# A change to a kernel

A Trainium2 kernel in raw Bass. Each change is traced through the code before it is run; then its result is given, and at the end why.

## The inputs

From the reference program:

~~~python
D_MODEL = 1024
BATCH = 1
SEQ = 512
DEPTH = 1
HEAD_DIM = 64
NSA_HEADS = 8
NSA_KV_HEADS = 2
NSA_GROUP = NSA_HEADS // NSA_KV_HEADS
CMP_LEN = 32
CMP_STRIDE = 16
CMP_HID = 128
SLC_LEN = 64
SLC_TOPN = 16
WINDOW = 512
DSA_HEADS = 8
DSA_KV_RANK = 128
IDX_HEADS = 8
IDX_DIM = 64
DSA_TOPK_MAX = 256
N_EXPERTS = 32
MOE_TOPK = 4
D_EXPERT = 1024
SWIGLU_LIMIT = 7.0
SWIGLU_ALPHA = 1.702
REL_BUCKETS = 32
REL_MAX_DIST = 128
N_BIAS_HEADS = NSA_HEADS + DSA_HEADS
Q_BLOCK = 128
MOE_ROW_BLOCK = 128
NORM_EPS = 1e-6
NEG = -1e30
kernel_name = 'hybrid_nsa_dsa_moe_block'
_drawn_inputs = setup_inputs
def setup_inputs(seed: int = 0) -> dict:
    key = jax.random.key(seed)
    ks = jax.random.split(key, 32)
    L, D, dk = DEPTH, D_MODEL, HEAD_DIM
    d_in = sum(_in_widths())
    f32 = jnp.float32
    def nrm(k, shape, scale):
        return jax.random.normal(k, shape, f32) * scale
    def gain(k, n):
        return 1.0 + 0.02 * jax.random.normal(k, (L, n), f32)
    return {
        'x': jax.random.normal(ks[0], (BATCH, SEQ, D), f32),
        'attn_norm': gain(ks[1], D),
        'w_in': nrm(ks[2], (L, D, d_in), D ** -0.5),
        'nsa_q_norm': gain(ks[3], dk),
        'nsa_k_norm': gain(ks[4], dk),
        'cmp_k_pe': nrm(ks[5], (L, CMP_LEN, dk), 0.1),
        'cmp_k_w1': nrm(ks[6], (L, CMP_LEN * dk, CMP_HID), (CMP_LEN * dk) ** -0.5),
        'cmp_k_b1': nrm(ks[7], (L, CMP_HID), 0.01),
        'cmp_k_w2': nrm(ks[8], (L, CMP_HID, dk), CMP_HID ** -0.5),
        'cmp_v_pe': nrm(ks[9], (L, CMP_LEN, dk), 0.1),
        'cmp_v_w1': nrm(ks[10], (L, CMP_LEN * dk, CMP_HID), (CMP_LEN * dk) ** -0.5),
        'cmp_v_b1': nrm(ks[11], (L, CMP_HID), 0.01),
        'cmp_v_w2': nrm(ks[12], (L, CMP_HID, dk), CMP_HID ** -0.5),
        'dsa_kv_norm': gain(ks[13], DSA_KV_RANK),
        'dsa_w_uk': nrm(ks[14], (L, DSA_KV_RANK, dk), DSA_KV_RANK ** -0.5),
        'dsa_w_uv': nrm(ks[15], (L, DSA_KV_RANK, dk), DSA_KV_RANK ** -0.5),
        'dsa_q_norm': gain(ks[16], dk),
        'dsa_k_norm': gain(ks[17], dk),
        'w_branch_a': nrm(ks[18], (L, NSA_HEADS * dk, D), (NSA_HEADS * dk) ** -0.5),
        'w_branch_b': nrm(ks[19], (L, DSA_HEADS * dk, D), (DSA_HEADS * dk) ** -0.5),
        'w_out': nrm(ks[20], (L, D, D), D ** -0.5),
        'rel_bias': nrm(ks[21], (REL_BUCKETS, N_BIAS_HEADS), 0.2),
        'ffn_norm': gain(ks[22], D),
        'w_router': nrm(ks[23], (L, D, N_EXPERTS), D ** -0.5),
        'b_router': nrm(ks[24], (L, N_EXPERTS), 0.01),
        'w_gate_up': nrm(ks[25], (L, N_EXPERTS, D, 2 * D_EXPERT), D ** -0.5),
        'b_gate_up': nrm(ks[26], (L, N_EXPERTS, 2 * D_EXPERT), 0.01),
        'w_down': nrm(ks[27], (L, N_EXPERTS, D_EXPERT, D), D_EXPERT ** -0.5),
        'b_down': nrm(ks[28], (L, N_EXPERTS, D), 0.01),
    }
def setup_inputs(seed=0):
    import zlib
    import numpy as np
    out = dict(_drawn_inputs(seed))
    spreads = {}
    factors = {'nsa_q_norm': 4.773,
     'nsa_k_norm': 4.259,
     'cmp_k_pe': 3.171,
     'cmp_k_b1': 8.0,
     'cmp_v_b1': 24.83,
     'dsa_kv_norm': 3.247,
     'dsa_q_norm': 3.641,
     'dsa_k_norm': 6.757,
     'b_gate_up': 8.0,
     'b_down': 21.638,
     'cmp_v_pe': 2.919,
     'b_router': 2.78}
    for name, (base, spread) in spreads.items():
        noise = np.random.default_rng([zlib.crc32(name.encode()), seed]).standard_normal(out[name].shape)
        drawn = base * np.exp(spread * noise) if base else spread * noise
        out[name] = __import__('jax').numpy.asarray(drawn.astype(out[name].dtype))
    for name, factor in factors.items():
        out[name] = (out[name] * factor).astype(out[name].dtype)
    return out
~~~

## The kernel

This version passes the check below. Parts that the changes do not touch are left out, as marked.

~~~python
import math
import numpy as np
import concourse.bass as bass
from concourse import mybir
F32 = mybir.dt.float32
F32R = mybir.dt.float32r
I32 = mybir.dt.int32
U32 = mybir.dt.uint32
ALU = mybir.AluOpType
ACT = mybir.ActivationFunctionType
AX = mybir.AxisListType
P = 128
S = 512
# ... lines 14 to 17 left out
NH = 8
N_CMP = (S - 32) // 16 + 1
N_BUCKETS = 32
MASKED = -1e30
TAKEN = -3e38
# ... lines 23 to 40 left out
def pre_moe(nc, io, sb, sem, bank, mem):
# ... lines 42 to 49 left out
    top8 = sb("top8", [P, 8], 19.75)
# ... lines 51 to 62 left out
    w1 = sb("w1", [P, 2, 16, P], 0)
# ... lines 64 to 86 left out
    score = [None, sb("score1", [P, 2 * P], 181), sb("score2", [P, 3 * P], 182), sb("score3", [P, 4 * P], 183.5)]
# ... lines 88 to 112 left out
    ik_copied, w1_loaded, c_copied = sem("ik_copied"), sem("w1_loaded"), sem("c_copied")
# ... lines 114 to 118 left out
    aux_made, aux_out = sem("aux_made"), sem("aux_out")
    idx_made, idx_relu, idx_added, causal_cut = sem("idx_made"), sem("idx_relu"), sem("idx_added"), sem("causal_cut")
    windows_made, gains_scaled = sem("windows_made"), sem("gains_scaled")
    sel_masked = sem("sel_masked")
# ... lines 123 to 132 left out
    w_in = io["w_in"][0].rearrange("(c p) n -> p c n", p=P)
    branch = [io[n][0].rearrange("(c p) n -> p c n", p=P) for n in ("w_branch_a", "w_branch_b")]
    w_out = io["w_out"][0].rearrange("(c p) n -> p c n", p=P)
    CKV, IW, IK = 0, P, P + NH
    GROUPS = [[(CKV, 1816, P), (IW, 2520, NH), (IK, 2456, HD)], [(0, 1944, 512)], [(0, 1304, 512)],
              [(0, 0, 512)], [(0, 512, 512)], [(0, 1024, 280)]]
    G_CKV, G_IQ, G_BQ, G_AQ, G_CS, G_W = range(6)
    units = [[(dst, w_in[:, 4 * half:4 * half + 4, src:src + n]) for dst, src, n in g]
             for g in GROUPS for half in range(2)]
    GATE, BRANCH, OUT = "gate", "branch", "out"
    MERGE = []
    for c in range(2):
        for ab in range(2):
            MERGE.append((GATE, ab, c, [len(units), len(units) + 1]))
            col = 2528 + ab * D + c * 512
            units += [[(0, w_in[:, 4 * half:4 * half + 4, col:col + 512])] for half in range(2)]
        for ab in range(2):
            MERGE.append((BRANCH, ab, c, [len(units)]))
            units += [[(0, branch[ab][:, :, c * 512:c * 512 + 512])]]
    for c in range(2):
        MERGE.append((OUT, 0, c, [len(units), len(units) + 1]))
        units += [[(0, w_out[:, 4 * half:4 * half + 4, c * 512:c * 512 + 512])] for half in range(2)]
    N_UNITS = len(units)
    P1_UNITS = 2 * len(GROUPS)
    NG = len(GROUPS)
    group_units = [[2 * g, 2 * g + 1] for g in range(NG)] + [m[3] for m in MERGE]
    steps_before = [sum(len(v) + 3 for v in group_units[:g]) for g in range(len(group_units) + 1)]
    def bank_made(g, t):
        return steps_before[g] + len(group_units[g]) + t
    def unit_used(u):
        g = next(i for i, v in enumerate(group_units) if u in v)
        return steps_before[g + 1] if u == group_units[g][-1] else steps_before[g] + 1
    def unit_loaded(u):
        return 16 * sum(len(units[v]) for v in range(u % 3, u + 1, 3))
    def unit_width(u):
        return max(dst + src.shape[-1] for dst, src in units[u])
    AUX = ["vec0", "vec1", "ik", "ckvT", "kv"] + [f"bias{h}" for h in range(2 * NH)] \
        + [f"bqT{c}" for c in range(4)] + ["ck", "cv"] + [f"aqT{c}" for c in range(4)] \
        + ["hid", "kT0", "kT1", "kcvc", "kT2", "kT3", "kT4", "kcT"]
    def aux(name):
        return bank[:, 6 + AUX.index(name) % 2, :]
    items, batches, groups = [], [], []
    col = 0
    for mixer in ("nsa", "dsa"):
        for qi in range(NT):
            for g4 in range(2):
                g = len(groups)
                first = len(items)
                for kind in (("cmp", "sel", "win") if mixer == "nsa" else ("dsa",)):
                    b = len(batches)
                    n = 1 if kind == "cmp" else 4
                    for h in range(n):
                        width = 4 if kind == "cmp" else 1
                        items.append(dict(kind=kind, qi=qi, g4=g4, h=h, head=4 * g4 + h, batch=b, group=g,
                                          col=col, cols=width, start=h == 0, end=h == n - 1))
                        col += width
                    batches.append(dict(kind=kind, qi=qi, g4=g4, group=g, last=len(items) - 1))
                groups.append(dict(mixer=mixer, qi=qi, g4=g4, last=len(items) - 1,
                                   batches=(batches[-1:] if mixer == "dsa" else batches[-3:])))
    N_ITEMS = len(items)
    NSA_ITEMS = sum(it["kind"] != "dsa" for it in items)
    masks = [n for n, it in enumerate(items) if it["kind"] == "dsa" and it["qi"] > 0]
    def keys(it):
        return 8 * it["qi"] + 7 if it["kind"] == "cmp" else (it["qi"] + 1) * P
    AHEAD = 4
    S_BANKS, PT_BANKS = (0, 1, 2, 5), (3, 4)
    def s_bank(n):
        return bank[:, S_BANKS[n % AHEAD], :]
    def pT_bank(n):
        return bank[:, PT_BANKS[n % 2], :]
    def cview(n):
        it = items[n]
        return logit[n % 5][:, 0:4 * keys(it)].rearrange("p (h k) -> p h k", h=4)
    def sview(n):
        it = items[n]
        return s_bank(n)[:, 0:4 * keys(it)].rearrange("p (h k) -> p h k", h=4)
    def bias_of(it):
        c0 = 384 - it["qi"] * P
        if it["kind"] == "cmp":
            k = keys(it)
            return bias[:, 4 * it["g4"]:4 * it["g4"] + 4, c0 + 31:c0 + 31 + 16 * (k - 1) + 1:16]
# ... lines 214 to 219 stand in the diff
            sp.dma_start(x_in[:, t, :], io["x"][0, t * P:(t + 1) * P, :]).then_inc(x_loaded[t], 16)
# ... lines 221 to 226 stand in the diff
            for dst, src in units[u]:
                sp.dma_start(w_raw[u % 3][:, :, dst:dst + src.shape[-1]], src).then_inc(w_loaded[u % 3], 16)
            if u == P1_UNITS + 3:
                sp.wait_ge(o_lo_out, len(groups))
                sp.dma_start(x2[:], io["x"][0].rearrange("(t p) d -> p t d", p=P)).then_inc(x_reloaded, 16)
    def pool(pl):
        pl.memset(ident[:], 1.0).then_inc(consts_made, 1)
        pl.memset(flip[:], 1.0).then_inc(consts_made, 1)
        pl.memset(row_ok[:], 1.0).then_inc(consts_made, 1)
        pl.wait_ge(consts_made, 3)
        pl.affine_select(out=ident[:], in_=ident[:], compare_op=ALU.is_equal, fill=0.0, base=0,
                         pattern=[[-1, P]], channel_multiplier=1).then_inc(consts_made, 1)
        pl.affine_select(out=flip[:], in_=flip[:], compare_op=ALU.is_equal, fill=0.0, base=1 - P,
                         pattern=[[1, P]], channel_multiplier=1).then_inc(consts_made, 1)
        pl.affine_select(out=row_ok[:], in_=row_ok[:], compare_op=ALU.is_ge, fill=0.0, base=-31,
                         pattern=[[0, 1]], channel_multiplier=1).then_inc(consts_made, 1)
        pl.wait_ge(aux_out, AUX.index("vec1") + 1)
        pl.dma_start(io["vec_dram"], vec[:]).then_inc(vec_stored, 16)
        pl.wait_ge(vec_stored, 16)
        for q in range(4):
            if q >= 2:
                pl.wait_ge(aux_made, AUX.index(f"bias{4 * q - 5}") + 1)
            src = bass.AP(io["vec_dram"].tensor, 4 * q * 5 * P, [[1, P], [5 * P, 4], [1, S]])
            pl.dma_start(hankel[q % 2][:], src).then_inc(hankel_loaded[q % 2], 16)
            if q == 1:
                pl.wait_ge(aux_out, AUX.index("ik") + 1)
                pl.dma_start(ikT[HD:P, :], ikT[0:HD, :]).then_inc(ik_copied, 16)
        for qi in range(1, NT):
            pl.wait_ge(idx_added, qi * NH)
            part = score[qi][:, qi * P:(qi + 1) * P]
            pl.affine_select(out=part, in_=part, compare_op=ALU.is_ge, fill=MASKED, base=0,
                             pattern=[[-1, P]], channel_multiplier=1).then_inc(causal_cut, 1)
        pl.wait_ge(aux_out, AUX.index("cv") + 1)
        for kv in range(2):
# ... lines 261 to 269 stand in the diff
            pl.wait_ge(sel_masked, it["qi"])
            pl.wait_ge(pT_made, n - 4)
            pl.tensor_tensor(logit[n % 5][:, 0:keys(it)], bias_of(it), score[it["qi"]][:], ALU.add)\
                .then_inc(mask_added, 1)
        for n in masks:
            add_mask(n)
    def tensor(te):
        def mm3(out, a, b, first, last):
            te.matmul(out, a[0], b[0], start=first, stop=False)
            te.matmul(out, a[0], b[1], start=False, stop=False)
            return te.matmul(out, a[1], b[0], start=False, stop=last)
        def transpose(out, a):
            n = a.shape[0]
            return te.matmul(out, a, ident[0:n, 0:n], is_transpose=True, start=True, stop=True)
        def transpose_twice(out, a):
            transpose(out[0:HD], a)
            n = a.shape[0]
            return te.matmul(out[HD:P], a, ident[0:n, 0:n], start=True, stop=True)
        def aux_begin(name):
            n = AUX.index(name)
            if n >= 2:
                te.wait_ge(aux_out, n - 1)
            return aux(name)
        def hT(k, lo, n):
            return hT_hi[:, k, lo:lo + n], hT_lo[:, k, lo:lo + n]
        def wt(u, kk, lo, n):
            return w_hi[u % 2][:, kk, lo:lo + n], w_lo[u % 2][:, kk, lo:lo + n]
        te.wait_ge(tab_loaded, 32)
        te.wait_ge(tab_masked, 1)
        te.matmul(aux_begin("vec0")[0:2 * NH, 0:512], tab[:], hot[:, 0:512], start=True, stop=True).then_inc(aux_made, 1)
        te.matmul(aux_begin("vec1")[0:2 * NH, 0:P], tab[:], hot[:, 512:5 * P], start=True, stop=True).then_inc(aux_made, 1)
        te.wait_ge(consts_made, 6)
        for j in range(8):
            t, half = j // 2, j % 2
            te.wait_ge(normed, t + 1)
            if j >= 4:
                te.wait_ge(hT_lo_out, j - 3)
            for c in range(4):
                last = transpose(bank[:, j % 4, c * P:(c + 1) * P], h_rows[:, t, (4 * half + c) * P:(4 * half + c + 1) * P])
            last.then_inc(hT_made, 1)
        te.wait_ge(hT_lo_out, 8)
        def project(g, u):
            half = u % 2
            te.wait_ge(w_lo_made, u + 1)
            extra = {G_CKV: [("ik", IK, HD)], G_CS: [("ck", 0, P), ("cv", P, P)]}.get(g, [])
            for name, lo, n in extra:
                dst = aux_begin(name) if half == 0 else aux(name)
                for kk in range(4):
                    k = 4 * half + kk
                    m = mm3(dst[0:n, :], wt(u, kk, lo, n), hT(k, 0, S), k == 0, k == 7)
                if half == 1:
                    m.then_inc(aux_made, 1)
            for t in range(4):
                if half == 0 and g > 0:
                    te.wait_ge(proj_out, 4 * (g - 1) + t + 1)
                for kk in range(4):
                    k = 4 * half + kk
                    if g == G_IQ:
                        m = mm3(bank[:, t, :], wt(u, kk, t * P, P), hT(k, 0, S), k == 0, k == 7)
                    else:
                        lo, n = {G_CKV: (0, P + NH), G_BQ: (0, 512), G_AQ: (0, 512), G_CS: (256, 256), G_W: (0, 280)}[g]
                        m = mm3(bank[:, t, 0:n], hT(k, t * P, P), wt(u, kk, lo, n), k == 0, k == 7)
                if half == 1 or t == 3:
                    m.then_inc(proj_step, 1)
        def project_group(g):
            project(g, 2 * g)
            project(g, 2 * g + 1)
        def flip_bias(heads):
            for h in heads:
                dst = aux_begin(f"bias{h}")
                te.wait_ge(hankel_loaded[(h // 4) % 2], 16 * (h // 8 + 1))
                te.matmul(dst, flip[:], hankel[(h // 4) % 2][:, h % 4, :], start=True, stop=True).then_inc(aux_made, 1)
        def transpose_q(name, rows):
            for c in range(4):
                dst = aux_begin(f"{name}{c}")
                for t in range(NT):
                    m = transpose(dst[:, t * P:(t + 1) * P], rows[:, t * NH + 2 * c:t * NH + 2 * c + 2, :].rearrange("p h d -> p (h d)"))
                m.then_inc(aux_made, 1)
        project_group(G_CKV)
        project_group(G_IQ)
# ... lines 350 to 353 left out
        m.then_inc(aux_made, 1)
        dst = aux_begin("kv")
        te.wait_ge(small_loaded, SMALL_LOADS * 16)
        te.wait_ge(aux_out, AUX.index("ckvT") + 1)
        for t in range(NT):
            m = te.matmul(dst[:, t * P:(t + 1) * P], ckvT[:, t * P:(t + 1) * P], w_ukv[:], start=True, stop=True)
        m.then_inc(aux_made, 1)
# ... lines 361 to 368 left out
        for n in range(N_RELU):
# ... lines 370 to 379 left out
        te.wait_ge(w1_loaded, 32)
        te.wait_ge(windows_made, 4)
        dst = aux_begin("hid")
        for kv in range(2):
            for c in range(16):
                m = te.matmul(dst[:, 62 * kv:62 * kv + 62], w1[:, kv, c, :], windows[:, kv, c, :],
                              start=c == 0, stop=c == 15)
        m.then_inc(aux_made, 1)
        def transpose_k(j):
# ... lines 389 to 391 left out
            m.then_inc(aux_made, 1)
# ... lines 393 to 396 left out
        for kv in range(2):
            for g in range(2):
                m = te.matmul(dst[0:N_CMP, (2 * kv + g) * HD:(2 * kv + g + 1) * HD], hidT[:, kv, g, :], w2[:, kv, :],
                              start=True, stop=True)
        m.then_inc(aux_made, 1)
# ... lines 402 to 407 left out
        m.then_inc(aux_made, 1)
        te.wait_ge(aux_out, len(AUX))
        te.wait_ge(proj_out, 4 * NG)
        te.wait_ge(idx_relu, N_RELU)
# ... lines 412 to 474 left out
        def merge_group(m_):
# ... lines 476 to 481 left out
            for i, u in enumerate(us):
# ... lines 483 to 510 left out
    def scalar(ac):
        smalls = [
            (bq_gain[:], io["dsa_q_norm"][0].partition_broadcast(P)),
            (aq_gain[:], io["nsa_q_norm"][0].partition_broadcast(P)),
            (ckv_gain[:], io["dsa_kv_norm"][0].partition_broadcast(P)),
            (w_ukv[:, 0:HD], io["dsa_w_uk"][0]), (w_ukv[:, HD:2 * HD], io["dsa_w_uv"][0]),
            (w2[:, 0, :], io["cmp_k_w2"][0]), (w2[:, 1, :], io["cmp_v_w2"][0]),
            (pe[:], io["pe_cols"]), (b1[:], io["b1_cols"]),
            (k_gain[:, 4, :], io["dsa_k_norm"][0].partition_broadcast(P)),
        ] + [(k_gain[:, j, :], io["nsa_k_norm"][0].partition_broadcast(P)) for j in range(4)]
        assert len(smalls) == SMALL_LOADS
        ac.dma_start(tab[0:N_BUCKETS, :], io["rel_bias"]).then_inc(tab_loaded, 16)
        ac.dma_start(hot[:], io["bias_hot"]).then_inc(tab_loaded, 16)
        for dst, src in smalls:
            ac.dma_start(dst, src).then_inc(small_loaded, 16)
        def aux_copy(name, dst, src, func=ACT.Copy, inc=True, **kw):
            ac.wait_ge(aux_made, AUX.index(name) + 1)
# ... lines 528 to 560 left out
        for g in range(NG):
# ... lines 562 to 590 left out
            elif g == G_IQ:
                aux_copy("ckvT", ckvT[:], aux("ckvT"))
                v = aux("kv").rearrange("p (t n) -> p t n", t=NT)
                aux_copy("kv", k_rows[:, :, 4, :], v[:, :, 0:HD], inc=False)
                aux_copy("kv", v_dsa[:], v[:, :, HD:2 * HD])
# ... lines 596 to 603 left out
            elif g == G_AQ:
# ... lines 605 to 609 left out
                ac.wait_ge(aux_made, AUX.index("bqT3") + 1)
                for n in range(N_RELU):
                    w = (n // NH + 2) * P
                    ac.wait_ge(idx_made, n + 1)
                    if n >= 2:
                        ac.wait_ge(idx_added, n - 1)
# ... lines 616 to 626 left out
        for kv in range(2):
            ac.wait_ge(aux_made, AUX.index("hid") + 1)
            i = ac.activation(hidT[:, kv].rearrange("p g j -> p (g j)"), aux("hid")[:, 62 * kv:62 * kv + 62],
                              ACT.Gelu_apprx_tanh, bias=b1[:, kv:kv + 1])
# ... lines 631 to 640 left out
        ac.wait_ge(aux_out, AUX.index("kcvc") + 1)
# ... lines 642 to 648 left out
            ac.wait_ge(pT_made, n + 1)
            if it["start"] and it["batch"] >= 2:
                ac.wait_ge(pv_made, it["batch"] - 1)
            if it["kind"] == "cmp":
                dst, src = pT[it["batch"] % 2][0:keys(it), 0, :, :], pT_bank(n)[0:keys(it), :].rearrange("p (h q) -> p h q", h=4)
            else:
                n_kb = it["qi"] + 1
                dst = pT[it["batch"] % 2][:, 0:n_kb, it["h"], :]
                src = pT_bank(n)[:, 0:n_kb * P].rearrange("p (k q) -> p k q", k=n_kb)
            ac.activation(dst, src, ACT.Copy).then_inc(pT_out, 1)
        for n in range(N_ITEMS + 5):
            if n < N_ITEMS:
                it = items[n]
                ac.wait_ge(logit_made, n + 1)
                if it["kind"] == "cmp":
                    ac.activation(cview(n), cview(n), ACT.Exp).then_inc(exp_made, 1)
                else:
                    v = logit[n % 5][:, 0:keys(it)]
                    c = it["col"]
                    ac.activation(v, v, ACT.Exp, bias=neg_max[:, c:c + 1], scale=-1.0,
                                  accum_out=row_sum[:, c:c + 1]).then_inc(exp_made, 1)
            if 2 <= n < N_ITEMS + 2:
                move_pT(n - 2)
            if n >= 4:
                for g, gr in enumerate(groups):
                    if gr["last"] == n - 4:
                        ac.wait_ge(pv_made, sum(1 for b in batches if b["group"] <= g))
                        ac.activation(*o_view(oT_hi, g), ACT.Copy).then_inc(o_hi_out, 1)
            if n == EARLY_SPLIT:
                split_unit(P1_UNITS)
        for m_, (kind, ab, c, us) in enumerate(MERGE):
            if m_ == 0:
                split_unit(us[1])
            following = MERGE[m_ + 1][3] if m_ + 1 < len(MERGE) else []
            for u in following[:1]:
                split_unit(u)
            if kind == GATE:
                for t in range(NT):
                    wait_bank(NG + m_, t)
                    if c == 1 and t == 0:
                        ac.wait_ge(branch_out, 4 * (ab + 1))
                    ac.activation(sig[:, ab, t, :], bank[:, 4 * (m_ % 2) + t, :], ACT.Sigmoid).then_inc(gate_out, 1)
            if m_ != 7:
                for u in following[1:]:
                    split_unit(u)
            if m_ == 7:
                for j in range(8):
                    t, half = j // 2, j % 2
                    ac.wait_ge(mT_made, j + 1)
                    ac.activation(mT_hi[:, 4 * half:4 * half + 4, t * P:(t + 1) * P],
                                  bank[:, j, :].rearrange("p (c q) -> p c q", c=4), ACT.Copy).then_inc(mT_hi_out, 1)
                for u in following[1:]:
                    split_unit(u)
    def o_view(dst, g):
        gr = groups[g]
        c0 = (0 if gr["mixer"] == "nsa" else 4) + 2 * gr["g4"]
        return (dst[:, c0:c0 + 2, gr["qi"] * P:(gr["qi"] + 1) * P],
                bank[:, 6 + g % 2, 0:2 * P].rearrange("p (h q) -> p h q", h=2))
    def vector(ve):
        count = [0]
        def step(instruction):
            count[0] += 1
            instruction.then_inc(dve_step, 1)
            ve.wait_ge(dve_step, count[0])
        def mean(n, cols, width, rows=P):
            ve.tensor_scalar(stat[0:rows, 1, 0:cols], stat[0:rows, 0, 0:cols], 1.0 / width, EPS, ALU.mult, ALU.add)                .then_inc(mean_made, 1)
        def inverse(n, cols, rows=P):
            ve.wait_ge(root_made, n)
            step(ve.reciprocal(stat[0:rows, 3, 0:cols], stat[0:rows, 2, 0:cols]))
        def norm_rows(n, rows, gain, sq=None, parts=P):
            _, a, b = rows.shape
            sq = junk[:, 0:a * b].rearrange("p (a b) -> p a b", a=a) if sq is None else sq
            ve.wait_ge(squared, NT - 1 + n + 1)
            step(ve.reduce_sum(stat[0:parts, 0, 0:a], sq, axis=AX.X))
            mean(n, a, b, parts)
            inverse(n, a, parts)
            step(ve.tensor_tensor(rows, rows, stat[0:parts, 3, 0:a].unsqueeze(2).to_broadcast([parts, a, b]), ALU.mult))
            ve.tensor_tensor(rows, rows, gain, ALU.mult).then_inc(normed, 1)
        def split_unit(u):
            n = unit_width(u)
# ... lines 729 to 734 stand in the diff
            ve.wait_ge(squared, t + 1)
            ve.tensor_scalar(stat[:, 1, t:t + 1], stat[:, 0, t:t + 1], 1.0 / D, EPS, ALU.mult, ALU.add).then_inc(h_mean, 1)
            ve.wait_ge(h_root, t + 1)
            step(ve.reciprocal(stat[:, 3, t:t + 1], stat[:, 2, t:t + 1]))
            ve.wait_ge(gain_loaded, 16)
            ve.scalar_tensor_tensor(h_rows[:, t, :], x_in[:, t, :], stat[:, 3, t:t + 1], attn_gain[:], ALU.mult, ALU.mult)                .then_inc(normed, 1)
        ve.wait_ge(small_loaded, 16 * SMALL_LOADS)
        ve.tensor_scalar(bq_gain[:], bq_gain[:], HD ** -0.5, None, ALU.mult).then_inc(gains_scaled, 1)
        ve.tensor_scalar(aq_gain[:], aq_gain[:], HD ** -0.5, None, ALU.mult).then_inc(gains_scaled, 1)
        split_unit(0)
        for j in range(8):
            t, half = j // 2, j % 2
            ve.wait_ge(hT_hi_out, j + 1)
            v = (slice(None), slice(4 * half, 4 * half + 4), slice(t * P, (t + 1) * P))
            ve.tensor_tensor(hT_lo[v], bank[:, j % 4, :].rearrange("p (c q) -> p c q", c=4), hT_hi[v].bitcast(F32),
                             ALU.subtract).then_inc(hT_lo_out, 1)
        split_unit(1)
        split_unit(2)
        split_unit(3)
        norm_rows(1, ckv_rows[:], ckv_gain[:].unsqueeze(1).to_broadcast([P, NT, P]))
        split_unit(4)
        split_unit(5)
        split_unit(6)
        split_unit(7)
        ve.wait_ge(gains_scaled, 2)
        norm_rows(2, bq_rows[:], bq_gain[:].unsqueeze(1).to_broadcast([P, NT * NH, HD]))
        split_unit(8)
        split_unit(9)
        norm_rows(3, aq_rows[:], aq_gain[:].unsqueeze(1).to_broadcast([P, NT * NH, HD]))
        for n in range(N_RELU):
            qi, h = n // NH + 1, n % NH
            w = (qi + 1) * P
            ve.wait_ge(idx_relu, n + 1)
            if h == 0:
                if qi == 1:
                    ve.wait_ge(aux_made, AUX.index("bias15") + 1)
                ve.tensor_scalar(score[qi][:], idx_act[n % 2][:, 0:w], iw[:, qi, h:h + 1], None, ALU.mult).then_inc(idx_added, 1)
            else:
                ve.wait_ge(idx_added, n)
                ve.scalar_tensor_tensor(score[qi][:], idx_act[n % 2][:, 0:w], iw[:, qi, h:h + 1], score[qi][:],
                                        ALU.mult, ALU.add).then_inc(idx_added, 1)
        split_unit(10)
        split_unit(11)
        ve.wait_ge(idx_made, N_RELU)
        ve.wait_ge(c_copied, 8 * 16)
        for kv in range(2):
            for a in range(2):
                src = cT[:, kv, :, 16 * a:16 * a + 16 * N_CMP].rearrange("p g (j b two) -> p b g j two", b=8, two=2)[:, :, :, :, 0]
                ve.tensor_tensor(windows[:, kv, 8 * a:8 * a + 8, :].rearrange("p b (g j) -> p b g j", g=2), src,
                                 pe[:, kv, 8 * a:8 * a + 8].unsqueeze(2).unsqueeze(3).to_broadcast([P, 8, 2, N_CMP]),
                                 ALU.add).then_inc(windows_made, 1)
        k_flat = k_rows[:].rearrange("p t j d -> p (t j) d")
        ve.wait_ge(squared, NT + 4)
        step(ve.reduce_sum(stat[:, 0, 0:5 * NT], k_square[:], axis=AX.X))
        mean(4, 5 * NT, HD)
# ... lines 790 to 805 stand in the diff
            if n in masks:
                ve.wait_ge(mask_added, masks.index(n) + 1)
            elif n >= 5:
                ve.wait_ge(pT_made, n - 4)
            ve.wait_ge(s_made, n + 1)
            c = it["col"]
            if it["kind"] == "cmp":
                step(ve.tensor_tensor(cview(n), sview(n), bias_of(it), ALU.add))
                step(ve.reduce_max(neg_max[:, c:c + 4], cview(n), axis=AX.X))
                ve.tensor_tensor(cview(n), cview(n), neg_max[:, c:c + 4].unsqueeze(2).to_broadcast([P, 4, w]), ALU.subtract)\
                    .then_inc(logit_made, 1)
            else:
                add = logit[n % 5][:, 0:w] if n in masks else bias_of(it)
                ve.tensor_tensor_reduce(out=logit[n % 5][:, 0:w], in0=s_bank(n)[:, 0:w], in1=add, scale=-1.0,
                                        scalar=-TAKEN, op0=ALU.add, op1=ALU.min, accum_out=neg_max[:, c:c + 1])\
                    .then_inc(logit_made, 1)
        def scale_p(n):
            it = items[n]
            c, w = it["col"], it["cols"]
            ve.wait_ge(exp_made, n + 1)
            co = coef[:, c:c + w]
            if it["kind"] == "cmp":
                step(ve.reduce_sum(row_sum[:, c:c + 4], cview(n), axis=AX.X))
            step(ve.reciprocal(co, row_sum[:, c:c + w]))
            if it["kind"] == "cmp":
                h0 = 12 * it["g4"]
                step(ve.tensor_tensor(co, co, gates[:, it["qi"], h0:h0 + 10:3], ALU.mult))
                if it["qi"] == 0:
                    step(ve.tensor_scalar(co, co, row_ok[:], None, ALU.mult))
                ve.tensor_tensor(cview(n), cview(n), co.unsqueeze(2).to_broadcast([P, 4, keys(it)]), ALU.mult)\
                    .then_inc(p_scaled, 1)
            else:
                v = logit[n % 5][:, 0:keys(it)]
                g = 3 * it["head"] + {"sel": 1, "win": 2}.get(it["kind"], 0)
                gate = gates[:, it["qi"], g:g + 1]
                if it["kind"] == "dsa":
                    ve.tensor_scalar(v, v, co, None, ALU.mult).then_inc(p_scaled, 1)
                else:
                    ve.tensor_scalar(v, v, co, gate, ALU.mult, ALU.mult).then_inc(p_scaled, 1)
        ve.wait_ge(idx_made, N_RELU)
# ... lines 846 to 857 stand in the diff
                for g, gr in enumerate(groups):
                    if gr["last"] == n - 4:
                        ve.wait_ge(o_hi_out, g + 1)
                        dst, src = o_view(oT_lo, g)
                        ve.tensor_tensor(dst, src, o_view(oT_hi, g)[0].bitcast(F32), ALU.subtract).then_inc(o_lo_out, 1)
            if n == EARLY_SPLIT:
                split_unit(P1_UNITS)
        for m_, (kind, ab, c, us) in enumerate(MERGE):
            if m_ == 0:
                split_unit(us[1])
            following = MERGE[m_ + 1][3] if m_ + 1 < len(MERGE) else []
            for u in following[:1]:
                split_unit(u)
            if m_ == len(MERGE) - 1:
                mem["split_biases"](ve)
            cols = slice(c * 512, c * 512 + 512)
            for t in range(NT):
                src = bank[:, 4 * (m_ % 2) + t, :]
                if kind == BRANCH:
                    ve.wait_ge(gate_out, 4 * (2 * c + ab) + t + 1)
                    ve.wait_ge(proj_step, bank_made(NG + m_, t))
                    if ab == 0:
                        ve.tensor_tensor(merged[:, t, cols], src, sig[:, 0, t, :], ALU.mult).then_inc(branch_out, 1)
                    else:
                        step(ve.tensor_tensor(sig[:, 1, t, :], src, sig[:, 1, t, :], ALU.mult))
                        ve.tensor_tensor(merged[:, t, cols], merged[:, t, cols], sig[:, 1, t, :], ALU.add).then_inc(branch_out, 1)
                elif kind == OUT:
                    ve.wait_ge(x_reloaded, 16)
                    ve.wait_ge(proj_step, bank_made(NG + m_, t))
                    ve.tensor_tensor(x2[:, t, cols], src, x2[:, t, cols], ALU.add).then_inc(x2_made, 1)
                    if c == 1 and t > 0:
                        mem["norm_x2"](ve, t - 1)
            if m_ == 7:
                for j in range(8):
                    t, half = j // 2, j % 2
                    ve.wait_ge(mT_hi_out, j + 1)
                    v = (slice(None), slice(4 * half, 4 * half + 4), slice(t * P, (t + 1) * P))
                    ve.tensor_tensor(mT_lo[v], bank[:, j, :].rearrange("p (c q) -> p c q", c=4), mT_hi[v].bitcast(F32),
                                     ALU.subtract).then_inc(mT_lo_out, 1)
            for u in following[1:]:
                split_unit(u)
    mem.update(proj_step=proj_step, mT_lo_out=mT_lo_out, w_lo_made=w_lo_made, n_units=N_UNITS,
               after_branches=steps_before[NG + 8], after_out=steps_before[NG + 10])
    return dict(sync=sync, pool=pool, tensor=tensor, scalar=scalar, vector=vector)
def moe(nc, io, out, sb, sem, bank, mem):
    ident, x2 = mem["ident"], mem["x2"]
    dve_step = mem["dve_step"]
    tri = sb("tri", [P, P], 0)
    ones = sb("ones", [P, P], 0.5)
    tokT = sb("tokT", [P, P], 1.5, I32)
    gateT = sb("gateT", [P, P], 2)
    hot64 = sb("hot64", [2 * NE, NE], 2.5)
    b_raw = sb("b_raw", [2 * NE, 3 * D], 4)
    b_parts = sb("b_parts", [2 * NE, 3 * D], 188, F32R)
    ffn_gain = sb("ffn_gain", [P, D], 124)
    square = sb("ffn_square", [P, D], 128)
    h2 = sb("h2", [P, NT, D], 108)
    h2T = sb("h2T", [P, DC, S], 156)
    w_router = sb("w_router_sb", [P, DC, NE], 132)
    b_router = sb("b_router_sb", [P, NE], 133)
    fstat = sb("fstat", [P, 4, NT], 133.25)
    onehot = sb("onehot", [P, NT, TOPK, NE], 200)
    picked = sb("picked", [P, NT, TOPK, NE], 202)
    logits = sb("logits", [P, NT, NE], 204)
    chosen = sb("chosen", [P, NT, NE], 204.5)
    place = sb("place", [P, NT, NE], 205)
    top_val = sb("top_val", [P, NT, 8], 205.5)
    top_idx = sb("top_idx", [P, NT, 8], 205.75, U32)
    top_f = sb("top_f", [P, NT, TOPK], 206)
    gate = sb("gate", [P, NT, TOPK], 206.125)
    gate_sum = sb("gate_sum", [P, NT], 206.25)
    row_of = sb("row_of", [P, NT * TOPK], 206.375)
    token_i = sb("token_i", [P, NT, TOPK], 206.5, I32)
    token_f = sb("token_f", [P, NT, TOPK], 206.625)
    gate_lo = sb("gate_lo", [P, NT, TOPK], 206.75)
    gate_hi = sb("gate_hi", [P, NT, TOPK], 206.875, F32R)
    iota_row_i = sb("iota_row_i", [P, S], 136, I32)
    iota_row = sb("iota_row", [P, S], 100)
    row_hot = sb("row_hot", [P, NT * TOPK, S], 68, F32R)
    entries = sb("entries", [P, NT * TOPK, 3, NE], 102, F32R)
# ... lines 938 to 991 left out
    gate_up = io["w_gate_up"][0].rearrange("e (c p) n -> e p c n", p=P)
    down = io["w_down"][0].rearrange("e (c p) n -> e p c n", p=P)
# ... lines 994 to 1021 left out
    def load_unit(sp, s, p, m, e_gu, e_dn, m_dn=None):
# ... lines 1023 to 1033 left out
    def sync(sp):
        sp.wait_ge(proj_step, after_branches)
        sp.dma_start(b_raw[0:NE, 0:2 * D], io["b_gate_up"][0]).then_inc(bias_in, 16)
        sp.dma_start(b_raw[NE:2 * NE, 0:2 * D], io["b_gate_up"][0]).then_inc(bias_in, 16)
        sp.dma_start(b_raw[0:NE, 2 * D:3 * D], io["b_down"][0]).then_inc(bias_in, 16)
        sp.dma_start(b_raw[NE:2 * NE, 2 * D:3 * D], io["b_down"][0]).then_inc(bias_in, 16)
# ... lines 1040 to 1042 left out
        sp.dma_start(ffn_gain[:], io["ffn_norm"][0].partition_broadcast(P)).then_inc(gain_in, 16)
        sp.dma_start(w_router[:], io["w_router"][0].rearrange("(c p) e -> p c e", p=P)).then_inc(router_in, 16)
        sp.dma_start(b_router[:], io["b_router"][0].partition_broadcast(P)).then_inc(router_in, 16)
# ... lines 1046 to 1048 left out
        for t in range(NT):
            sp.wait_ge(h2_made, t + 1)
            sp.dma_start(io["h2_dram"][t * P:(t + 1) * P, :], h2[:, t, :]).then_inc(h2_stored, 16)
# ... lines 1052 to 1076 left out
    def pool(pl):
# ... lines 1078 to 1083 left out
        pl.affine_select(out=tri[:], in_=tri[:], compare_op=ALU.is_gt, fill=0.0, base=0,
                         pattern=[[1, P]], channel_multiplier=-1).then_inc(moe_consts, 1)
        pl.affine_select(out=hot64[:], in_=hot64[:], compare_op=ALU.not_equal, fill=1.0, base=0,
                         pattern=[[-1, NE]], channel_multiplier=1).then_inc(moe_consts, 1)
        pl.wait_ge(moe_consts, 6)
        pl.affine_select(out=hot64[:], in_=hot64[:], compare_op=ALU.not_equal, fill=1.0, base=-NE,
                         pattern=[[-1, NE]], channel_multiplier=1).then_inc(moe_consts, 1)
# ... lines 1091 to 1099 left out
        def early(e, p):
            pl.indirect_dma_start(xg[p][:], None, io["h2_dram"], bass.IndirectOffsetOnAxis(tok_col[p][:], 0),
# ... lines 1102 to 1150 left out
        def more_rows(e, column, n):
# ... lines 1152 to 1156 left out
            pl.indirect_dma_start(xg[0][:], None, io["h2_dram"], bass.IndirectOffsetOnAxis(tok_col[0][:], 0),
# ... lines 1158 to 1342 left out
        def y_rows(e, p, wait=True):
# ... lines 1344 to 1403 left out
    def norm_x2(ve, t):
        step = mem["step"]
        ve.wait_ge(f_squared, t + 1)
        ve.tensor_scalar(fstat[:, 1, t:t + 1], fstat[:, 0, t:t + 1], 1.0 / D, EPS, ALU.mult, ALU.add).then_inc(f_mean, 1)
        ve.wait_ge(f_root, t + 1)
        step(ve.reciprocal(fstat[:, 3, t:t + 1], fstat[:, 2, t:t + 1]))
        ve.wait_ge(gain_in, 16)
        ve.scalar_tensor_tensor(h2[:, t, :], x2[:, t, :], fstat[:, 3, t:t + 1], ffn_gain[:], ALU.mult, ALU.mult)\
# ... lines 1412 to 1418 left out
    def vector(ve):
        step = mem["step"]
# ... lines 1421 to 1423 left out
        step(ve.tensor_copy(iota_row[:], iota_row_i[:]))
        step(ve.tensor_copy(token_f[:], token_i[:]))
        ve.wait_ge(router_in, 32)
        ve.wait_ge(logits_made, 1)
        step(ve.tensor_tensor(logits[:], bank[:, 4, 0:NT * NE].rearrange("p (t e) -> p t e", t=NT),
                              b_router[:].unsqueeze(1).to_broadcast([P, NT, NE]), ALU.add))
        for t in range(NT):
            step(ve.max(top_val[:, t, :], logits[:, t, :]))
            step(ve.max_index(top_idx[:, t, :], top_val[:, t, :], logits[:, t, :]))
        step(ve.tensor_copy(top_f[:], top_idx[:, :, 0:TOPK]))
        ve.tensor_tensor(gate[:], top_val[:, :, 0:TOPK], top_val[:, :, 0:1].to_broadcast([P, NT, TOPK]), ALU.subtract)\
            .then_inc(gate_diff, 1)
        step(ve.tensor_tensor(onehot[:].rearrange("p t k e -> p (t k) e"),
# ... lines 1437 to 1440 left out
        step(ve.reduce_sum(gate_sum[:], gate[:], axis=AX.X))
        step(ve.reciprocal(gate_sum[:], gate_sum[:]))
        step(ve.tensor_tensor(gate[:], gate[:], gate_sum[:].unsqueeze(2).to_broadcast([P, NT, TOPK]), ALU.mult))
        step(ve.tensor_copy(gate_hi[:], gate[:]))
        step(ve.tensor_tensor(gate_lo[:], gate[:], gate_hi[:].bitcast(F32), ALU.subtract))
        for part, value in enumerate((token_f[:], gate_hi[:].bitcast(F32), gate_lo[:])):
            ve.tensor_tensor(entries[:, :, part, :], onehot[:].rearrange("p t k e -> p (t k) e"),
                             value.rearrange("p t k -> p (t k)").unsqueeze(2).to_broadcast([P, NT * TOPK, NE]), ALU.mult)\
                .then_inc(entries_made, 1)
        ve.wait_ge(place_made, 1)
        step(ve.tensor_copy(place[:], bank[:, 5, 0:NT * NE].rearrange("p (t e) -> p t e", t=NT)))
        for t in range(NT):
            last = ve.tensor_tensor(picked[:, t], onehot[:, t], place[:, t, :].unsqueeze(1).to_broadcast([P, TOPK, NE]), ALU.mult)
        step(last)
        step(ve.reduce_sum(row_of[:], picked[:].rearrange("p t k e -> p (t k) e"), axis=AX.X))
        for j in range(NT * TOPK):
            ve.tensor_scalar(row_hot[:, j, :], iota_row[:], row_of[:, j:j + 1], None, ALU.is_equal).then_inc(row_hot_made, 1)
        step(ve.reduce_max(busiest_f[:], bank[:, 5, NT * NE:(NT + 1) * NE], axis=AX.X))
# ... lines 1459 to 1462 left out
        step(ve.tensor_copy(gateT[:].rearrange("p (e b) -> p e b", b=SLOTS), tableT[:, 1]))
# ... lines 1464 to 1474 left out
        def swiglu(s, p, between=None):
# ... lines 1476 to 1483 left out
            ve.scalar_tensor_tensor(lin[:], lin[:], 1.0, glu[:], ALU.add, ALU.mult).then_inc(lin_made, 1)
            ve.wait_ge(lin_made, 2 * s + 2)
            ve.wait_ge(sg_made, s + 1)
            ve.tensor_tensor(act_rows[:], lin[:], sg[:], ALU.mult).then_inc(act_made, 1)
# ... lines 1488 to 1516 left out
        def more_vectors(e, column, n):
# ... lines 1518 to 1535 left out
            ve.scalar_tensor_tensor(lin[:], lin[:], 1.0, glu[:], ALU.add, ALU.mult).then_inc(lin_made, 1)
            ve.wait_ge(lin_made, 2 * NE + 2 * n + 2)
            ve.wait_ge(more_sg, n + 1)
            ve.tensor_tensor(act_rows[:], lin[:], sg[:], ALU.mult).then_inc(more_act, 1)
            rows(False, aT_lo, aT_hi)
            splits(GU, GU + DN)
        more_blocks(ve, more_vectors, begin=lambda: ve.sem_inc(more_lo, RING))
    return dict(sync=sync, pool=pool, tensor=tensor, scalar=scalar, vector=vector)
def program(nc, io, out):
# ... lines 1545 to 1549 left out
    for n in ("consts_made", "x2_made", "dve_step", "act_step"):
        mem[n] = nc.alloc_semaphore(n)
    pre = pre_moe(nc, io, sb, nc.alloc_semaphore, bank, mem)
    exp = moe(nc, io, out, sb, nc.alloc_semaphore, bank, mem)
# ... lines 1554 to 1574 left out
INPUTS = ["x", "attn_norm", "w_in", "nsa_q_norm", "nsa_k_norm", "cmp_k_w1", "cmp_k_w2", "cmp_v_w1", "cmp_v_w2",
          "dsa_kv_norm", "dsa_w_uk", "dsa_w_uv", "dsa_q_norm", "dsa_k_norm", "w_branch_a", "w_branch_b", "w_out",
          "rel_bias", "ffn_norm", "w_router", "b_router", "w_gate_up", "b_gate_up", "w_down", "b_down"]
def kernel(**inputs):
# ... lines 1579 to 1587 left out
    io = {n: nc.dram_tensor(n, a.shape, mybir.dt.from_np(a.dtype), kind="ExternalInput").ap() for n, a in arrays.items()}
    for n, shape in (("vec_dram", (2 * NH, 5 * P)), ("h2_dram", (S, D))):
        io[n] = nc.dram_tensor(n, shape, F32, kind="Internal").ap()
    out = nc.dram_tensor("out", (1, S, D), F32, kind="ExternalOutput").ap()
    program(nc, io, out)
    return run_bass_kernel_spmd(nc, [arrays], core_ids=[0]).results[0]["out"]
~~~

## The check

Each version is built for the chip and then run in the instruction-level simulator with its race detector on. The run must end, and the outputs must be finite and agree with the reference within bounds. A version can fail by a data race, a semaphore race, a deadlock, NaN or inf, wrong values, a read of memory that it has not written, or a refusal by the build. The simulator fills memory that was never written with NaN and refuses most reads of bytes that still belong to an earlier tile.

## Change 1, to the kernel above

~~~diff
--- before.py
+++ after.py
@@ -214,6 +214,7 @@
         return bias[:, it["head"] + (NH if it["kind"] == "dsa" else 0), c0:S]
     N_RELU = 3 * NH
     ROUNDS = KEEP // 8
+    EARLY_ROUNDS = 12
     EARLY_SPLIT = NSA_ITEMS // 2
     def sync(sp):
         for t in range(NT):
@@ -221,6 +222,11 @@
             if t == 0:
                 sp.dma_start(attn_gain[:], io["attn_norm"][0].partition_broadcast(P)).then_inc(gain_loaded, 16)
         for u in range(N_UNITS):
+            if u == P1_UNITS + 1:
+                sp.wait_ge(aux_made, AUX.index("aqT3") + 1)
+                sp.wait_ge(idx_added, N_RELU)
+                for kv, name in enumerate(("cmp_k_w1", "cmp_v_w1")):
+                    sp.dma_start(w1[:, kv], io[name][0].rearrange("(c p) h -> p c h", p=P)).then_inc(w1_loaded, 16)
             if u >= 3:
                 sp.wait_ge(w_hi_made, u - 2)
                 sp.wait_ge(w_lo_made, u - 2)
@@ -261,9 +267,6 @@
             for g in range(2):
                 pl.dma_start(cT[0:HD, kv, g, :], craw[kv][g * HD:(g + 1) * HD, :]).then_inc(c_copied, 16)
                 pl.dma_start(cT[HD:P, kv, g, 0:S - 1], craw[kv][g * HD:(g + 1) * HD, 1:S]).then_inc(c_copied, 16)
-        pl.wait_ge(aux_made, AUX.index("aqT3") + 1)
-        for kv, name in enumerate(("cmp_k_w1", "cmp_v_w1")):
-            pl.dma_start(w1[:, kv], io[name][0].rearrange("(c p) h -> p c h", p=P)).then_inc(w1_loaded, 16)
         pl.wait_ge(aux_made, AUX.index("hid") + 1)
         def add_mask(n):
             it = items[n]
@@ -729,6 +732,15 @@
             ve.wait_ge(w_hi_made, u + 1)
             ve.tensor_tensor(w_lo[u % 2][:, :, 0:n], w_raw[u % 3][:, :, 0:n], w_hi[u % 2][:, :, 0:n].bitcast(F32),
                              ALU.subtract).then_inc(w_lo_made, 1)
+        def top8_of(r):
+            if r % ROUNDS == 0:
+                ve.wait_ge(causal_cut, r // ROUNDS + 1)
+            step(ve.max(top8[:], score[r // ROUNDS + 1][:]))
+        def take_top8(r):
+            sc = score[r // ROUNDS + 1][:]
+            step(ve.match_replace(sc, top8[:], sc, TAKEN))
+            if r % ROUNDS == ROUNDS - 1:
+                ve.tensor_scalar(sc, sc, TAKEN / 2, MASKED, ALU.is_gt, ALU.mult).then_inc(sel_masked, 1)
         mem["step"] = step
         ve.memset(tab[N_BUCKETS:N_BUCKETS + 1, :], MASKED).then_inc(tab_masked, 1)
         for t in range(NT):
@@ -790,16 +802,10 @@
         inverse(4, 5 * NT)
         step(ve.tensor_tensor(k_flat, k_flat, stat[:, 3, 0:5 * NT].unsqueeze(2).to_broadcast([P, 5 * NT, HD]), ALU.mult))
         ve.tensor_tensor(k_rows[:], k_rows[:], k_gain[:].unsqueeze(1).to_broadcast([P, NT, 5, HD]), ALU.mult).then_inc(normed, 1)
+        for n in range(EARLY_ROUNDS):
+            top8_of(n)
+            take_top8(n)
         norm_rows(5, kc_rows[:], k_gain[0:N_CMP, 0:2, :], sq=junk[0:N_CMP, 0:P].rearrange("p (a b) -> p a b", a=2), parts=N_CMP)
-        def top8_of(r):
-            if r % ROUNDS == 0:
-                ve.wait_ge(causal_cut, r // ROUNDS + 1)
-            step(ve.max(top8[:], score[r // ROUNDS + 1][:]))
-        def take_top8(r):
-            sc = score[r // ROUNDS + 1][:]
-            step(ve.match_replace(sc, top8[:], sc, TAKEN))
-            if r % ROUNDS == ROUNDS - 1:
-                ve.tensor_scalar(sc, sc, TAKEN / 2, MASKED, ALU.is_gt, ALU.mult).then_inc(sel_masked, 1)
         def make_logit(n):
             it = items[n]
             w = keys(it)
@@ -846,12 +852,12 @@
         ve.wait_ge(proj_out, 4 * NG)
         ve.wait_ge(aux_out, len(AUX))
         for n in range(N_ITEMS + 5):
-            if n < 3 * ROUNDS:
-                top8_of(n)
+            if EARLY_ROUNDS + n < 3 * ROUNDS:
+                top8_of(EARLY_ROUNDS + n)
             if n < N_ITEMS:
                 make_logit(n)
-            if n < 3 * ROUNDS:
-                take_top8(n)
+            if EARLY_ROUNDS + n < 3 * ROUNDS:
+                take_top8(EARLY_ROUNDS + n)
             if 1 <= n <= N_ITEMS:
                 scale_p(n - 1)
             if n >= 4:
~~~

### Trace

1. The diff, hunk by hunk.
- Constant `EARLY_ROUNDS = 12`.
- `sync`: at `u == P1_UNITS + 1` (13) it waits on `aux_made` and `idx_added`, then issues two DMAs into `w1` (offset 0, 2·16·128·4 = 16 KiB), incrementing `w1_loaded`.
- `pool`: that pair of DMAs and its `aux_made` wait are removed.
- `vector`: `top8_of` and `take_top8` are defined earlier.
- `vector`: rounds 0..11 run before `norm_rows(5, ...)`, touching `top8` (19.75 KiB, 32 bytes), `score[1]` (181 to 182 KiB), `causal_cut` and `dve_step`.
- Main loop: round index becomes `EARLY_ROUNDS + n`.

2. Names and operands of the moved DMA. `AUX`, `aux_made`, `idx_added`, `w1`, `w1_loaded` are locals of `pre_moe`, and `N_RELU` (24) is set just above `sync`. Source and destination are fp32, so no cast is asked of the sync queue. Each transfer has 128 partitions and 16 runs of 512 bytes: about 128 data descriptors for each of 16 engines, far under the 65,535 that the Trainium skill's DMA page gives as the limit.

3. Semaphore count. Two DMAs each add 16 and the reader has `te.wait_ge(w1_loaded, 32)`. Two in flight share the semaphore, but 32 is their full sum, so no partial count passes. No other increment of `w1_loaded` is printed.

4. Can `sync` hang at u = 13? Units 0 to 12 are issued by then; unit 12 needs `w_hi_made` and `w_lo_made` at 10, and the latter comes from `split_unit(9)`, before `norm_rows(3, ...)`. The relu loop on vector needs the index projections (groups 0 and 1, units 0 to 3) and `bias15`; `aqT3` needs the query rows of G_AQ (units 6 and 7). Even group W uses only units 10 and 11, already issued. `hid`, the first printed user of `w1`, follows `aqT3` in `AUX` order. Nothing printed that leads to the two waits needs unit 13 or `w1`, and unit 13 is not split until the merge begins (`split_unit(us[1])`). No cycle.

5. Which waits did the pool queue hold before the old w1 load, and does sync keep them?
- `idx_added` at `qi * NH` for qi = 3, i.e. 24. The new wait is `idx_added, N_RELU`, also 24. That covers the last reads of `idx_act` and, through vector's waits, the scalar writes before them.
- `aux_out` at cv+1. `aux_begin("aqT3")` waits for `aux_out >= index(aqT3) - 1 = index(cv) + 3`, so `aux_made` at aqT3+1 implies it.
- `vec_stored`: pool waited on it before issuing any hankel load, and tensor waits on `hankel_loaded` before the flips, which precede aqT3.
- Hankel reads by tensor: all bias flips precede aqT3 in `AUX` order.
- The `aux_out` wait for ik precedes the ikT copy; the tensor wait on `ik_copied` is in unprinted code.

6. One thing pool order never gave is completion of the `cT` copies out of `craw`: the old code issued w1 right behind them with no `c_copied` wait. The Trainium skill's DMA page states that placement on one queue does not order two DMAs. Does `craw` lie within 0 to 16 KiB? Its placement is in left-out lines. With the pool no longer issuing both, even issue order between them is gone. The printed lines give no overlap, so this stays a residual risk and not a finding.

7. Later users of the first 16 KiB. The write now comes from another queue but still before tensor's `w1_loaded` wait; the last read is the `hid` matmul, and pool still waits `aux_made` at hid+1 before its mask work. That wait also subsumes the removed aqT3 wait on pool.

8. Early rounds and `score[1]`. `ROUNDS` is 16 (`KEEP // 8` with KEEP = 128, matching the reference top-k), so r = 0..11 all address `score[1]` and only r = 0 waits, on `causal_cut` 1. Pool produces it after `idx_added` 8, and its affine_select is the last writer. Could vector wait for ever? It has already passed `c_copied` at 128, whose DMAs pool issues after all three cuts. The score is live data since the relu loop, so changing it in place earlier meets no foreign tile. Pool's cuts for qi = 2 and 3 touch other ranges: 182 to 183.5 and 183.5 to 185.5 KiB.

9. Order within a round: `step(ve.max(...))` waits for completion before `match_replace` reads `top8`, and that one is stepped before the next `max`. The preceding `k_rows` multiply is unstepped, but neither op reads or writes `k_rows`. The following `norm_rows(5)` uses `stat`, `junk` and `kc_rows`, none touched by the rounds.

10. `top8` is also written sooner, at 19.75 KiB. `w1` ends at 16 KiB, so it is clear of that. Could `windows` (2·16·62·4 = 7936 bytes), `junk`, or another short-lived tile cover it? Their addresses are left out. Its declaration stands early in `pre_moe`, and printed MoE tiles skip from 16 KiB to 68 KiB; neither proves an overlap or excludes one.

11. Main loop indices. n = 0 runs round 12; n = 3 runs round 15 and gives `sel_masked` 1; n = 4 starts `score[2]` with `causal_cut` 2; n = 19 gives 2; n = 20 starts `score[3]` with `causal_cut` 3; n = 35 runs round 47 and gives 3; n = 36 runs none. Total 12 + 36 = 48 rounds, each once. `take_top8` of a round still follows its `top8_of`, with only `make_logit` between, which does not write `top8`.

12. Consumers. NSA items number 8·9 = 72; DSA items with qi = 1 start at 80, qi = 2 at 88, qi = 3 at 96. `make_logit(80)` needs mask 1, given after n = 3; `make_logit(96)` needs `sel_masked` 3, given at n = 35. An earlier mask might overwrite a live logit buffer? `pl.wait_ge(pT_made, n - 4)` still holds add_mask(n) until item n-5 is transposed. `score` is not rewritten after its masking op, so pool's reads are safe.

13. The `dve_step` count. Each round gives two steps as before, with the same total and one engine incrementing; `step` computes its own wait value, so the reordering stays consistent.

14. Weighing. The riskiest new access is the `w1` write from the sync queue. `sp.wait_ge(idx_added, N_RELU)` with the aqT3 wait closes it against the visible previous users. The early `top8` write and `craw` depend on unprinted offsets. Arithmetic, counts and waits all hold, so the forecast is that the version passes.

Verdict before the run: it passes the check (chance of passing: 80 in 100).

### Result

The version passed the check.

## Why change 1 passed

A near version failed with a data race:

~~~text
RaceCondition: Single-core race (core 0)
WRITE(w1_73) without proper synchronization with prior op READ(idx_act0_74) which is DVE instruction #71, but this WRITE is only synchronized with DVE instructions through #70. The current op is SDMA packets on HWDGE queue of SP (qSPDynamicHW) engines 0,1,2,3,4,5,6,7,8,9,10,11,12,13,14,15 (#22 on engine 0).
[cut]
~~~

From that version to this one:

~~~diff
--- before.py
+++ after.py
@@ -225,4 +225,5 @@
             if u == P1_UNITS + 1:
                 sp.wait_ge(aux_made, AUX.index("aqT3") + 1)
+                sp.wait_ge(idx_added, N_RELU)
                 for kv, name in enumerate(("cmp_k_w1", "cmp_v_w1")):
                     sp.dma_start(w1[:, kv], io[name][0].rearrange("(c p) h -> p c h", p=P)).then_inc(w1_loaded, 16)
~~~

The change could most easily have broken at the moved `w1` load. In the pool queue it stood behind `pl.wait_ge(idx_added, qi * NH)`, whose last trip waits for 24, as well as behind the `aqT3` wait. On the sync queue only waits written there protect it, and `sp.wait_ge(idx_added, N_RELU)` restores the 24.

The near version differs by that line alone. Its message names WRITE(w1_73) against READ(idx_act0_74), DVE instruction #71, with synchronization only through #70, so `w1` shares bytes with the first `idx_act` buffer. The message gives only the number of the read. Counted from 1 with waits left out, the printed vector instructions put the relu loop at #49 to #72. #71 is then the trip n = 22, a `ve.scalar_tensor_tensor` and the last reader of `idx_act[0]`. The bound #70 fits too: on the scalar queue the last relu, n = 23, waits for `idx_added` at n - 1 = 22, which is reached by #70. That the `aqT3` wait reaches back to this scalar wait is inferred, since some of the lines between them are left out.

Every trip of that loop increments `idx_added`, 24 in all, so the added wait covers every read. Sync cannot hang there: the relu loop needs no unit from 13 on, and unit 13 is first split in the merge.

The deciding rule comes from the message and the code: a DMA on one engine's queue that overwrites a buffer must wait for its last reader when that is an instruction of another engine.

On a chip. No chip run of this version is shown, and a pass in the simulator leaves that open.

The trace in hindsight. The forecast was right. Step 5 decided it: it listed the waits that pool's order had given the load and matched the 24 of `idx_added` with the new sync line, naming the `idx_act` reads. The recount agrees: 72 NSA items, masks first needed at 80, 88 and 96, rounds ending at n = 3, 19 and 35, and 12 + 36 = 48 rounds. Step 5 could not see that `w1` and `idx_act` overlap, since the placement is left out; the near run shows it. Step 8 takes `KEEP` from the reference, its definition being left out. The doubts in steps 6 and 10, over `craw` and an early `top8` write, rested on left-out offsets; the pass settles them for the checker only.

To carry over. When a DMA moves to another engine's queue, list every wait that stood before it on the old queue, in earlier loops too, and check that the new queue waits for the last reader of whatever shared those bytes.
